# A change to a kernel

A Trainium2 kernel in raw Bass. Each change is traced through the code before it is run; then its result is given, and at the end why.

## The inputs

From the reference program:

~~~python
D_MODEL = 1024
BATCH = 1
SEQ = 256
DEPTH = 1
POOL_WINDOWS = (2, 4, 8, 16)
N_POOL_GROUPS = len(POOL_WINDOWS)
POOL_GROUP_DIM = D_MODEL // 8
POOL_WIDTH = N_POOL_GROUPS * POOL_GROUP_DIM
SSD_WIDTH = D_MODEL
SSD_HEAD_DIM = 64
SSD_HEADS = SSD_WIDTH // SSD_HEAD_DIM
SSD_GROUPS = 2
HEADS_PER_GROUP = SSD_HEADS // SSD_GROUPS
SSD_STATE = 128
SSD_CONV = 4
SSD_CHUNK = 128
CONV_DIM = SSD_WIDTH + 2 * SSD_GROUPS * SSD_STATE
MIX_WIDTH = POOL_WIDTH + SSD_WIDTH
IN_PROJ_DIM = POOL_WIDTH + SSD_WIDTH + CONV_DIM + SSD_HEADS
PEER_HEADS = 8
PEER_TOPK = 16
N_KEYS = 128
N_EXPERTS = N_KEYS * N_KEYS
D_KEY = 256
PEER_BLOCK = 128
N_MOD = 6
EPS = 1e-6
CHUNK = 64
LRU_WIDTH = D_MODEL
LRU_HEADS = 8
LRU_HEAD_DIM = LRU_WIDTH // LRU_HEADS
LRU_CONV = 4
LRU_C = 8.0
CONV_WIDTH = D_MODEL
CONV_GROUPS = 8
CONV_K = 3
N_BRANCHES = 2
IN_COLS = 2 * LRU_WIDTH + 3 * CONV_WIDTH + N_BRANCHES * D_MODEL
PEER_NKEYS = 128
PEER_N = PEER_NKEYS * PEER_NKEYS
PEER_DKEY = 256
def setup_inputs(seed=0):
    out = dict(first_inputs(seed))
    for name, value in second_inputs(seed + 1).items():
        if name != "x":
            out[name + "_2"] = value
    return out
def setup_inputs(seed=0):
    import zlib
    import numpy as np
    out = dict(_drawn_inputs(seed))
    spreads = {}
    factors = {'norm_mix': 2.856,
     'norm_ffn': 3.074,
     'pool_b': 3.633,
     'conv_b': 3.037,
     'ssd_norm': 3.465,
     'conv_a_b_2': 2.71,
     'b_a_2': 41.267,
     'b_x_2': 28.609,
     'final_g_2': 23.828,
     'd_skip': 19.202}
    for name, (base, spread) in spreads.items():
        noise = np.random.default_rng([zlib.crc32(name.encode()), seed]).standard_normal(out[name].shape)
        drawn = base * np.exp(spread * noise) if base else spread * noise
        out[name] = __import__('jax').numpy.asarray(drawn.astype(out[name].dtype))
    for name, factor in factors.items():
        out[name] = (out[name] * factor).astype(out[name].dtype)
    return out
~~~

## The kernel

This version passes the check below. Parts that the changes do not touch are left out, as marked.

~~~python
import numpy as np
import concourse.bass as bass
from concourse import mybir
from contextlib import ExitStack
P = 128
D = 1024
KC = D // P
T = 256
TT = T // P
POOL_W = (2, 4, 8, 16)
NPOOL = len(POOL_W)
UPAD = max(POOL_W)
# ... lines 13 to 20 left out
TAPS_B = 3
PH = 8
# ... lines 23 to 28 stand in the diff
LOWEST = -3.0e38
_COLS = [("c", 8), ("b_ada", 48), ("norm_mix", 8), ("norm_ffn", 8), ("pool_b", 4), ("pool_scale", 4),
# ... lines 31 to 39 left out
CIDENT, CONES, CMASK, CIOTA = 0, P, 2 * P, 3 * P
NCONST = 4 * P
def decoder_kernel(nc, A, out):
# ... lines 43 to 48 left out
    ds = bass.ds
    ctx = ExitStack()
    with ctx:
        def sb(name, shape, dt=fp32):
            return ctx.enter_context(nc.sbuf_tensor(name, shape, dt))
        sems = {}
        def S(name):
            if name not in sems:
                sems[name] = ctx.enter_context(nc.semaphore(name))
            return sems[name]
# ... lines 59 to 61 left out
        HC = KC // 2
        def normed(eng, tag, halves=2):
            eng.wait_ge(S("norm_done"), 2 * NORMED.index(tag) + halves)
        def split_ready(eng, tag, halves=2):
            eng.wait_ge(S("h_split"), 2 * SPLITS.index(tag) + halves)
# ... lines 67 to 73 left out
        ring_lo = sb("ring_lo", [P, RING, BLK], fp32r)
        arena = sb("arena", [P, 32768])
        wf = sb("wf", [P, 2, 512])
# ... lines 77 to 83 stand in the diff
        lru_s = sb("lru_s", [P, 8, 8])
        PS = [ctx.enter_context(nc.psum_tensor(f"ps{i}", [P, 512], fp32)) for i in range(8)]
# ... lines 86 to 88 left out
        iota = cst[:, CIOTA:CIOTA + P]
# ... lines 90 to 92 left out
        def region(at, *shape):
            n = int(np.prod(shape))
            v = arena[:, at:at + n]
            if len(shape) == 2:
                return v.rearrange("p (a b) -> p a b", b=shape[1])
            if len(shape) == 3:
                return v.rearrange("p (a b c) -> p a b c", b=shape[1], c=shape[2])
            return v
# ... lines 101 to 126 left out
        p_t = region(11808, NPOOL, T)
# ... lines 128 to 136 stand in the diff
        tv = region(22016, TT, PH, TOPK)
        tp = region(22272, TT, PH, TOPK).bitcast(u32)
        ab = region(22528, TT, 2, PH * TOPK).bitcast(u32)
        abf = region(23040, TT, 2, PH * TOPK)
        oh = region(24576, PH, TOPK, TOPK)
        pick = region(28672, TT, 3, PH * TOPK)
# ... lines 143 to 147 left out
        onehot = [[x_flat[:, (2 * k + half) * 512:(2 * k + half + 1) * 512] for half in range(2)] for k in range(2)]
        z_back = [x_flat[:, k * 512:(k + 1) * 512] for k in range(3)]
# ... lines 150 to 165 left out
        blocks = []
        def add(label, src, width=BLK, split=None):
            blocks.append((label, src, width, split))
# ... lines 169 to 175 stand in the diff
                mark("w_dt")
                add("w_in", A["w_dt"], KC * HEADS)
            add("w_in", A["w_in"][j], split="pool")
# ... lines 179 to 181 left out
        add("pool_w", A["pool_w"], NPOOL * P)
        mark("w_out")
        for m in range(KC):
# ... lines 185 to 191 stand in the diff
                add("wq", A[f"wq{l}"][j], split="dve")
            mark(f"keys{l}")
            for j in range(2):
# ... lines 195 to 201 stand in the diff
        for s in range(SECT * KC):
# ... lines 203 to 207 left out
            add("w_in2", A["w_in2"][s], split="pool")
        mark("w_out2")
# ... lines 210 to 235 stand in the diff
            return split_no[n] % RING
        def last_split(n):
# ... lines 238 to 244 stand in the diff
                if blocks[m][3]:
                    wait_parts(eng, m)
                else:
                    eng.wait_ge(S("block_used"), m + 1)
        def make_high(act, m, at=None):
            act.wait_ge(S(f"block_in{slot(m)}"), more_in(at) + 16 * (m // RING + 1))
            if at:
                act.wait_ge(S("block_used"), more(at) + (m - RING + 1))
            elif last_split(m) is not None:
                act.wait_ge(S("block_used"), last_split(m) + 1)
            nc.scalar.activation(ring_hi[:, part_slot(m), :], ring[:, slot(m), :],
                                 ACT.Copy).then_inc(S("high"), 1)
        def make_low(eng, ns, n, at=None):
# ... lines 258 to 264 stand in the diff
        @block.sync
        def _(sp):
            ADA_Q = 4
            def ada_load(s, k):
                buf = (ada_buf if s < 4 else ada_buf_late)[s % 2]
                w = KC * D // ADA_Q
                sp.dma_start(buf.rearrange("p c n -> p (c n)")[:, k * w:(k + 1) * w],
                             A["w_ada"][s][:, k * w:(k + 1) * w]).then_inc(S(f"ada_in{s % 2}_{k}"), 16)
            sp.dma_start(prm[:, :], A["prm"]).then_inc(S("prm_in"), 16)
            sp.dma_start(cst[:, :], A["cst"]).then_inc(S("cst_in"), 16)
            sp.dma_start(xT[:, :, :], A["xT"]).then_inc(S("x_in"), 16)
# ... lines 276 to 278 left out
            def load(n, src, width):
                wait_slot(sp, n)
                sp.dma_start(ring[:, slot(n), 0:width], src).then_inc(S(f"block_in{slot(n)}"), 16)
# ... lines 282 to 288 stand in the diff
                        src = A[f"{name}{l}"][i2]
# ... lines 290 to 347 stand in the diff
                label, src, width, _ = blocks[n]
                if label == "exp":
                    l = 0 if n == first["exp0"] else 1
                    experts(l)
                    n += 4 * PAIRS
                else:
                    load(n, src, width)
                    i = n - first["w_in"] - RING
                    if i == 0:
                        sp.dma_start(inv[:, :, :], A["inv"]).then_inc(S("inv_in"), 16)
                    if 0 <= i < 16 and i % 2 == 0:
                        if i % 8 == 0:
                            sp.wait_ge(S("ada_acc"), i // 8 + 1)
                        ada_load(2 + i // 8, i // 2 % 4)
                    if label == "pool_w":
                        sp.wait_ge(S("conv_ready"), 1)
                        sp.wait_ge(S("block_used"), first["w_dt"] + 1)
# ... lines 365 to 377 left out
        def _(pe):
# ... lines 379 to 501 left out
            for m in range(KC):
# ... lines 503 to 518 left out
                last.then_inc(S("block_used"), 1)
                if m == 5:
                    ada(4)
            def peer(l):
# ... lines 523 to 529 left out
                pe.wait_ge(S(f"q_evac{l}"), LISTS)
                for half in range(2):
                    n = first[f"keys{l}"] + half
                    full(pe, n)
                    for tt in range(TT):
                        for q in range(2):
                            for k in range(4):
                                i = half * 8 + q * 4 + k
                                last = mm(PS[(1 - tt) * 4 + half * 2 + q][:, k * P:(k + 1) * P],
                                          qT[:, i, tt * P:(tt + 1) * P],
                                          ring[:, slot(n), (i % 8) * P:(i % 8 + 1) * P], start=True, stop=True)
# ... lines 541 to 553 stand in the diff
                        if not (isinstance(it, int) and it == 0):
                            pe.wait_ge(S(f"g_evac{l}"), 2 * it + (half - 1))
                        for k in range(4):
                            last = mm(PS[half][:, k * P:(k + 1) * P], onehot[0][half][:, k * P:(k + 1) * P],
                                      onehot[1][half][:, k * P:(k + 1) * P], start=True, stop=True)
# ... lines 559 to 583 stand in the diff
                        wait_parts(pe, m + k, at)
                        for tt in range(TT):
                            a = k * T + tt * P
                            for f in range(2):
                                last = product(PS[tt * 2 + f][:, :],
                                               (w_hi[:, p % 2, a:a + P], w_lo[:, p % 2, a:a + P]),
# ... lines 590 to 625 stand in the diff
                        for k in range(4):
# ... lines 627 to 658 left out
        def _(act):
            A_ = nc.scalar.activation
# ... lines 661 to 732 left out
            A_(stT[:, 512:1024], PS[5][:, :], ACT.Copy).then_inc(S("st_ready"), 1)
            act.wait_ge(S("tok_ready"), 1)
            for h in range(HEADS):
# ... lines 736 to 739 left out
                A_(ecs[:, h % 2, :], PS[ROW_BANKS[h % 4]][:, CH:2 * CH], ACT.Exp).then_inc(S("ecs_ready"), 1)
# ... lines 741 to 745 left out
            def peer(l, x_sem):
                gelu = ACT.Gelu if l == 0 else ACT.Gelu_apprx_tanh
                norm_act(f"ffn{l}", xT[:, :, :], x_sem, (HC, KC), first_blocks=first[f"wq{l}"])
                split_h(f"ffn{l}", hT[:, :, :])
                def evac_q(j):
# ... lines 751 to 757 stand in the diff
                        for q in range(2):
                            i = half * 8 + q * 4
                            last = A_(sc[:, tt, i:i + 4, :],
# ... lines 761 to 769 stand in the diff
                        make_high(act, m + RING + k, at)
                    act.wait_ge(S("block_used"), more(at) + (m + 2))
# ... lines 772 to 777 stand in the diff
                    act.dma_start(dst, wf[:, p % 2, :]).then_inc(S(f"z_out{l}_{p % 2}"), 16)
                def gates(it):
                    for half in range(2):
                        act.wait_ge(S(f"g_ps{l}"), 2 * it + (half + 1))
                        t0 = it * 8 + half * 4
                        dst = G[:, :, t0:t0 + 4] if isinstance(it, int) else G[:, :, ds(t0, 4)]
# ... lines 784 to 855 stand in the diff
                            .then_inc(S(f"ytok_ready{l}"), 1)
# ... lines 857 to 861 left out
            A_(lru_s[:, 1, :], col("lam", 0, 8), ACT.Abs).then_inc(S("lam_abs"), 1)
            act.wait_ge(S("lam_abs"), 1)
            A_(lru_s[:, 1, :], lru_s[:, 1, :], ACT.Exp, scale=-1.0).then_inc(S("lam_exp"), 1)
            act.wait_ge(S("lam_1pe"), 1)
            A_(lru_s[:, 3, :], lru_s[:, 2, :], ACT.Ln).then_inc(S("lam_ln"), 1)
# ... lines 867 to 871 left out
            for s in range(SECT * KC):
                sec, j = s // KC, s % KC
                if s == 3 * KC:
                    for k in range(KC):
                        if k % 4 == 3:
                            act.wait_ge(S("block_used"), first["gates2"] + k // 4 + 1)
# ... lines 878 to 910 left out
        def _(dve):
            v = nc.vector
            counts = {}
            def link(ins, signal="dve_chain", by=1):
                counts[signal] = counts.get(signal, 0) + by
                ins.then_inc(S(signal), by)
                dve.wait_ge(S(signal), counts[signal])
            TTn, TS, STT = v.tensor_tensor, v.tensor_scalar, v.scalar_tensor_tensor
            def norm_dve(tag, src, dst, scale, shift=None):
                dve.wait_ge(S("rms"), NORMS.index(tag) + 1)
                link(v.reciprocal(rstd, rstd))
                for f in range(2):
                    half = range(f * HC, (f + 1) * HC)
# ... lines 924 to 930 left out
            def split_low(tag, src):
                for f in range(2):
                    half = slice(f * HC, (f + 1) * HC)
# ... lines 934 to 1045 left out
            for h in range(HEADS):
# ... lines 1047 to 1055 left out
                TTn(mdec[:, h % 2, :], dec[:, h % 2, :], cbt[:, g, :], ALU.mult).then_inc(S("mdec_ready"), 1)
# ... lines 1057 to 1061 left out
            dve.wait_ge(S("block_used"), first["pool_w"] + 1)
# ... lines 1063 to 1067 left out
            for m in range(KC):
# ... lines 1069 to 1071 left out
                dve.wait_ge(S("block_used"), first["w_out"] + 2 * m + 2)
# ... lines 1073 to 1093 stand in the diff
                norm_dve(f"ffn{l}", xT[:, :, :], hT[:, :, :], scale, shift)
                if l == 0:
                    ada_out(5)
# ... lines 1097 to 1229 stand in the diff
                        dve.wait_ge(S(f"yT_ps{l}"), q * 2 + tt + 1)
# ... lines 1231 to 1287 left out
            def merge(f):
                half = slice(f * HC, (f + 1) * HC)
# ... lines 1290 to 1306 left out
        def _(pool):
# ... lines 1308 to 1315 left out
            g_ = nc.gpsimd
            n = 0
            def link(ins):
                nonlocal n
                n += 1
                ins.then_inc(S("pool_chain"), 1)
                pool.wait_ge(S("pool_chain"), n)
            for g, w in enumerate(POOL_W):
                cur, half = u_pad[:, g, :], 0
                step = 1
                while step < w:
                    dst = p_sum[:, half, :]
                    link(g_.tensor_tensor(dst[:, UPAD:], cur[:, UPAD:], cur[:, UPAD - step:UPAD - step + T], ALU.add))
                    cur, half, step = dst, 1 - half, step * 2
# ... lines 1330 to 1334 left out
                    link(ins)
# ... lines 1336 to 1351 stand in the diff
            peer(1)
# ... lines 1353 to 1357 left out
def kernel(**inputs):
# ... lines 1359 to 1387 left out
    def down(t):
        return np.ascontiguousarray(t.reshape(NKEYS, NKEYS, KC, P).transpose(1, 3, 2, 0)).reshape(NKEYS, P, D)
    def up(t):
        return np.ascontiguousarray(t.reshape(NKEYS, NKEYS, D).transpose(1, 0, 2))
# ... lines 1392 to 1412 left out
    feed, A = {}, {}
    for name, a in arrays.items():
        a = np.ascontiguousarray(a)
        feed[f"in_{name}"] = a
        A[name] = nc.dram_tensor(f"in_{name}", a.shape, mybir.dt.from_np(a.dtype), kind="ExternalInput").ap()
    out = nc.dram_tensor("out", (P, KC, T), mybir.dt.float32, kind="ExternalOutput").ap()
    for name, shape in (("z0", (NKEYS // 2, P, 512)), ("z1", (NKEYS // 2, P, 512)), ("x_spill", (P, KC, T))):
        A[name] = nc.dram_tensor(f"kept_{name}", shape, mybir.dt.float32, kind="Internal").ap()
# ... lines 1421 to 1424 left out
~~~

## The check

Each version is built for the chip and then run in the instruction-level simulator with its race detector on. The run must end, and the outputs must be finite and agree with the reference within bounds. A version can fail by a data race, a semaphore race, a deadlock, NaN or inf, wrong values, a read of memory that it has not written, or a refusal by the build. The simulator fills memory that was never written with NaN and refuses most reads of bytes that still belong to an earlier tile.

## Change 1, to the kernel above

~~~diff
--- before.py
+++ after.py
@@ -23,6 +23,8 @@
 LISTS = 2 * PH
 TOPK = 16
 NKEYS = 128
+CROWN = 8
+NCAND = CROWN * TOPK + CROWN
 EPS = 1e-6
 RING = 3
 BLK = KC * P
@@ -77,7 +79,6 @@
         w_hi = sb("w_hi", [P, 2, 512], fp32r)
         w_lo = sb("w_lo", [P, 2, 512], fp32r)
         selT = sb("selT", [P, 3, T])
-        stage = sb("stage", [P, 3, 8])
         mod = sb("mod", [P, 48])
         cact = sb("cact", [P, 8])
         epsc = sb("epsc", [P, 1])
@@ -128,9 +129,9 @@
         qT = region(0, LISTS, T)
         sc = region(4096, TT, LISTS, NKEYS)
         sc2 = region(8192, TT, LISTS, NKEYS)
-        NC2 = TOPK * TOPK
-        cand = region(12288, TT, PH, NC2)
-        cand2 = region(16384, TT, PH, NC2)
+        cand = region(12288, TT, PH, NCAND)
+        cand2 = region(16384, TT, PH, NCAND)
+        past = region(23552, TT, PH * TOPK)
         vv = region(20480, TT, LISTS, TOPK)
         ii = region(20992, TT, LISTS, TOPK).bitcast(u32)
         iif = region(21504, TT, LISTS, TOPK)
@@ -169,7 +170,7 @@
         first = {}
         def mark(label):
             first[label] = len(blocks)
-        AHEAD, AHEAD_TOP = 36, 19
+        TOP = 35
         mark("w_in")
         for j in [*range(12, 24), *range(0, 12)]:
             if j == 0:
@@ -185,7 +186,7 @@
             add("w_out", A["w_out"][m][:, 0:BLK])
             add("w_out", A["w_out"][m][:, BLK:BLK + 4 * P], 4 * P)
         PAIRS = NKEYS // 2
-        TURNS = (PAIRS - AHEAD) // 2
+        NBACK = PAIRS - 2
         def peer_blocks(l):
             mark(f"wq{l}")
             for j in range(LISTS):
@@ -195,7 +196,7 @@
                 add("keys", A[f"keys{l}"][:, j * BLK:(j + 1) * BLK])
             mark(f"exp{l}")
             for i in range(4 * PAIRS):
-                add("exp", None, split="pool" if i < 2 * AHEAD + 2 else "dve")
+                add("exp", None, split="dve")
         peer_blocks(0)
         mark("w_in2")
         SECT = 7
@@ -210,26 +211,25 @@
         for m in range(KC):
             add("w_out2", A["w_out2"][m], split="dve")
         peer_blocks(1)
-        def down_ahead(l, p):
+        def down_block_no(l, p):
             return first[f"exp{l}"] + 2 * p
-        def up_ahead(l, p):
-            return first[f"exp{l}"] + 2 * AHEAD + 2 + 2 * p
-        def turn_block(l, s):
-            return first[f"exp{l}"] + 4 * AHEAD + 2 + 8 * s
+        def up_block_no(l, j):
+            return first[f"exp{l}"] + 2 * PAIRS + 2 * j
+        def pair_at(j):
+            return (j - 2) % PAIRS
         def more(at):
             return at[0] * at[1] if at else 0
         def more_in(at):
             return at[0] * (16 * at[1] // RING) if at else 0
+        def more_low(at):
+            return at[0] * (at[1] // RING) if at else 0
         def more_pairs(at):
             return 6 * at[0] if at else 0
-        split_no, low_no = [], []
-        seen = {"all": 0, "dve": 0, "pool": 0}
+        split_no = []
+        n_split = 0
         for _, _, _, who in blocks:
-            split_no.append(seen["all"])
-            low_no.append(seen[who] if who else None)
-            if who:
-                seen["all"] += 1
-                seen[who] += 1
+            split_no.append(n_split)
+            n_split += 1 if who else 0
         def slot(n):
             return n % RING
         def part_slot(n):
@@ -238,7 +238,7 @@
             before = [m for m in range(n) if blocks[m][3]]
             return before[-RING] if len(before) >= RING else None
         def wait_parts(eng, n, at=None):
-            eng.wait_ge(S(f"low_{blocks[n][3]}"), more(at) + (low_no[n] + 1))
+            eng.wait_ge(S(f"low{part_slot(n)}"), more_low(at) + (split_no[n] // RING + 1))
         def wait_slot(eng, n):
             m = n - RING
             if m >= 0:
@@ -258,7 +258,7 @@
             eng.wait_ge(S("high"), more(at) + (split_no[n] + 1))
             ns.tensor_tensor(ring_lo[:, part_slot(n), :], ring[:, slot(n), :],
                              ring_hi[:, part_slot(n), :].bitcast(fp32), ALU.subtract)\
-                .then_inc(S(f"low_{blocks[n][3]}"), 1)
+                .then_inc(S(f"low{part_slot(n)}"), 1)
         def full(eng, n):
             eng.wait_ge(S(f"block_in{slot(n)}"), 16 * (n // RING + 1))
         block = ctx.enter_context(nc.Block())
@@ -282,7 +282,7 @@
             def experts(l):
                 def table_load(name, i2, m, at=None):
                     if at:
-                        sp.wait_ge(S(f"low_{blocks[m - RING][3]}"), more(at) + (low_no[m - RING] + 1))
+                        wait_parts(sp, m - RING, at)
                         src = A[f"{name}{l}"][ds(i2, 1), :, :].rearrange("a p n -> (a p) n")
                     else:
                         wait_slot(sp, m)
@@ -290,58 +290,42 @@
                     sp.dma_start(ring[:, slot(m), :], src).then_inc(S(f"block_in{slot(m)}"), 16)
                 def down_loads(p, at=None):
                     for k in range(2):
-                        table_load("down", more(at) + (2 * p + k), down_ahead(l, p) + k, at)
+                        table_load("down", more(at) + (2 * p + k), down_block_no(l, p) + k, at)
+                def up_loads(j, at=None):
+                    for k in range(2):
+                        table_load("up", more(at) + (2 * pair_at(j) + k), up_block_no(l, j) + k, at)
+                def z_load(i, at=None):
+                    if i >= 3:
+                        sp.wait_ge(S(f"wf_ready{l}"), more_pairs(at) + i)
+                    src = A[f"z{l}"][ds(more_pairs(at) + i, 1), :, :].rearrange("a p n -> (a p) n") if at \
+                        else A[f"z{l}"][i]
+                    sp.dma_start(z_back[i % 3], src).then_inc(S(f"z_in{l}_{i % 3}"), 16)
                 for p in range(4):
                     down_loads(p)
-                with sp.Fori(0, 5) as q:
+                with sp.Fori(0, 9) as q:
                     for p in range(4, 10):
                         down_loads(p, (q, 12))
-                for p in range(34, AHEAD + 1):
+                for p in range(58, PAIRS - 2):
                     down_loads(p)
-                def z_load(p, at=None):
-                    if p >= 3:
-                        sp.wait_ge(S(f"wf_ready{l}"), more_pairs(at) + (p - 2))
-                    src = A[f"z{l}"][ds(more_pairs(at) + p, 1), :, :].rearrange("a p n -> (a p) n") if at \
-                        else A[f"z{l}"][p]
-                    sp.dma_start(z_back[p % 3], src).then_inc(S(f"z_in{l}_{p % 3}"), 16)
-                def up_loads(p, at=None):
-                    for k in range(2):
-                        table_load("up", more(at) + (2 * p + k), up_ahead(l, p) + k, at)
-                up_loads(0)
                 sp.wait_ge(S(f"g_ps{l}"), T // 4)
+                for i in range(3):
+                    sp.wait_ge(S(f"z_out{l}_{i % 2}"), 16 * (i // 2 + 1))
+                    z_load(i)
+                for p in range(PAIRS - 2, PAIRS):
+                    down_loads(p)
+                for j in range(3):
+                    up_loads(j)
                 for k in range(2):
-                    sp.wait_ge(S(f"z_out{l}_{k}"), 16 * (AHEAD_TOP // 2))
-                z_load(0)
-                z_load(1)
-                for p in range(1, 3):
-                    up_loads(p)
-                    z_load(p + 1)
-                with sp.Fori(0, 5) as q:
-                    for p in range(3, 9):
-                        up_loads(p, (q, 12))
-                        if p == 8:
-                            for k in range(2):
-                                sp.wait_ge(S(f"z_out{l}_{k}"), 16 * AHEAD // 2)
-                        z_load(p + 1, (q, 12))
-                for p in range(33, AHEAD):
-                    up_loads(p)
-                    if p + 1 < AHEAD:
-                        z_load(p + 1)
-                table = [("down", 2), ("down", 3), ("up", 0), ("up", 1), ("down", 4), ("down", 5), ("up", 2), ("up", 3)]
-                def turn_loads(s, q=None, rows=range(8)):
-                    for k, (name, add_i) in enumerate([table[r] for r in rows]):
-                        i2 = 2 * AHEAD + 4 * s + add_i
-                        table_load(name, 12 * q + i2 if q is not None else i2, turn_block(l, s) + k,
-                                   (q, 24) if q is not None else None)
-                turn_loads(0)
-                turn_loads(1)
-                with sp.Fori(0, 3) as q:
-                    for r in range(3):
-                        turn_loads(2 + r, q)
-                turn_loads(11)
-                turn_loads(12)
-                turn_loads(TURNS - 1, rows=(0, 1, 2, 3, 6, 7))
-                sp.wait_ge(S(f"wf_ready{l}"), AHEAD)
+                    sp.wait_ge(S(f"z_out{l}_{k}"), 16 * NBACK // 2)
+                with sp.Fori(0, 9) as q:
+                    for j in range(3, 9):
+                        up_loads(j, (q, 12))
+                        z_load(j, (q, 12))
+                for j in range(57, PAIRS):
+                    up_loads(j)
+                    if j < NBACK:
+                        z_load(j)
+                sp.wait_ge(S(f"wf_ready{l}"), PAIRS)
                 sp.dma_start(xT[:, :, :], A["x_spill"]).then_inc(S(f"x_back{l}"), 16)
             n = 0
             while n < len(blocks):
@@ -541,13 +525,13 @@
                     last.then_inc(S("block_used"), 1)
                 def down_block(m, p, k, at=None):
                     split_linear(m + k, PS[4 + p % 2][:, k * T:(k + 1) * T], at)
-                def down_ahead_pair(p, at=None, gate_turn=None):
+                def down_pair(p, at=None, gate_turn=None):
                     if p >= 2:
                         pe.wait_ge(S(f"act_done{l}"), more_pairs(at) + (p - 1))
                     for k in range(2):
                         if gate_turn is not None:
                             gates(gate_turn + k)
-                        down_block(down_ahead(l, p), p, k, at)
+                        down_block(down_block_no(l, p), p, k, at)
                 def gates(it):
                     for half in range(2):
                         pe.wait_ge(S(f"onehot{l}"), 2 * it + (half + 1))
@@ -559,25 +543,26 @@
                         last.then_inc(S(f"g_ps{l}"), 1)
                 pe.wait_ge(S(f"sc_ready{l}"), 1)
                 for p in range(6):
-                    down_ahead_pair(p)
-                with pe.Fori(0, 2) as q:
+                    down_pair(p)
+                with pe.Fori(0, 4) as q:
                     for p in range(6, 12):
-                        down_ahead_pair(p, (q, 12))
-                down_ahead_pair(AHEAD_TOP - 1)
+                        down_pair(p, (q, 12))
+                for p in range(30, TOP - 1):
+                    down_pair(p)
                 pe.wait_ge(S(f"sc_ready{l}"), 2)
                 for tt in range(TT):
                     pe.wait_ge(S(f"pick_ready{l}"), tt + 1)
                     for k in range(3):
                         last = nc.tensor.transpose(PS[2 + tt][:, k * P:(k + 1) * P], pick[:, tt, k, :], ident)
                     last.then_inc(S(f"pickT_ps{l}"), 1)
-                down_ahead_pair(AHEAD_TOP)
-                p0 = AHEAD_TOP + 1
-                for p in range(p0, p0 + 4):
-                    down_ahead_pair(p, None, 2 * (p - p0))
+                down_pair(TOP - 1)
+                for p in range(TOP, TOP + 4):
+                    down_pair(p, None, 2 * (p - TOP))
                 with pe.Fori(0, 2) as q:
-                    for p in range(p0 + 4, p0 + 10):
-                        down_ahead_pair(p, (q, 12), 12 * q + 2 * (p - p0))
-                down_ahead_pair(AHEAD)
+                    for p in range(TOP + 4, TOP + 10):
+                        down_pair(p, (q, 12), 12 * q + 2 * (p - TOP))
+                for p in range(TOP + 16, PAIRS):
+                    down_pair(p)
                 def up(m, p, at=None, start=False, stop=False):
                     pe.wait_ge(S(f"w_ready{l}"), more_pairs(at) + (p + 1))
                     for k in range(2):
@@ -590,36 +575,14 @@
                                                parts(m + k, f * 512, (f + 1) * 512),
                                                start and k == 0, stop and k == 1)
                         last.then_inc(S("block_used"), 1)
-                def down(m, p, at=None):
-                    pe.wait_ge(S(f"wf_ready{l}"), more_pairs(at) + (p - 1))
-                    for k in range(2):
-                        down_block(m, p, k, at)
                 pe.wait_ge(S(f"pickT_ready{l}"), TT)
                 pe.wait_ge(S(f"g_evac{l}"), T // 4)
-                for p in range(3):
-                    up(up_ahead(l, p), p, start=p == 0)
-                with pe.Fori(0, 5) as q:
-                    for p in range(3, 9):
-                        up(up_ahead(l, p), p, (q, 12))
-                for p in range(33, AHEAD):
-                    up(up_ahead(l, p), p)
-                def turn(s, at=None):
-                    m, p = turn_block(l, s), AHEAD + 2 * s
-                    down(m, p + 1, at)
-                    up(m + 2, p, at)
-                    down(m + 4, p + 2, at)
-                    up(m + 6, p + 1, at)
-                turn(0)
-                turn(1)
-                with pe.Fori(0, 3) as q:
-                    for r in range(3):
-                        turn(2 + r, (q, 24))
-                turn(11)
-                turn(12)
-                m = turn_block(l, TURNS - 1)
-                down(m, PAIRS - 1)
-                up(m + 2, PAIRS - 2)
-                up(m + 4, PAIRS - 1, stop=True)
+                for j in range(3):
+                    up(up_block_no(l, j), j, start=j == 0)
+                with pe.Fori(0, 10) as q:
+                    for j in range(3, 9):
+                        up(up_block_no(l, j), j, (q, 12))
+                up(up_block_no(l, PAIRS - 1), PAIRS - 1, stop=True)
                 for q in range(2):
                     for tt in range(TT):
                         pe.wait_ge(S(f"ytok_ready{l}"), 2 * q + tt + 1)
@@ -751,7 +714,7 @@
                     act.wait_ge(S("block_used"), first[f"wq{l}"] + j + 1)
                     A_(qT[:, j, :], PS[j % 4][:, 0:T], ACT.Copy).then_inc(S(f"q_evac{l}"), 1)
                 highs(first[f"wq{l}"], LISTS, evac_q)
-                make_high(act, down_ahead(l, 0))
+                make_high(act, down_block_no(l, 0))
                 for half in range(2):
                     act.wait_ge(S("block_used"), first[f"keys{l}"] + half + 1)
                     for tt in range(TT):
@@ -761,9 +724,9 @@
                                       PS[(1 - tt) * 4 + half * 2 + q][:, :].rearrange("p (a n) -> p a n", a=4),
                                       ACT.Copy)
                     last.then_inc(S(f"sc_ready{l}"), 1)
-                    make_high(act, down_ahead(l, 0) + 1 + half)
-                def ahead_pair(p, at=None, gate_turn=None):
-                    m = down_ahead(l, p)
+                    make_high(act, down_block_no(l, 0) + 1 + half)
+                def down_pair(p, at=None, gate_turn=None):
+                    m = down_block_no(l, p)
                     for k in range(2):
                         if gate_turn is not None:
                             gates(gate_turn + k)
@@ -772,6 +735,8 @@
                     if p >= 2:
                         act.wait_ge(S(f"z_out{l}_{p % 2}"), 8 * more_pairs(at) + 16 * (p // 2))
                     A_(wf[:, p % 2, :], PS[4 + p % 2][:, :], gelu).then_inc(S(f"act_done{l}"), 1)
+                    if p >= NBACK:
+                        return
                     act.wait_ge(S(f"act_done{l}"), more_pairs(at) + (p + 1))
                     dst = A[f"z{l}"][ds(more_pairs(at) + p, 1), :, :].rearrange("a p n -> (a p) n") if at \
                         else A[f"z{l}"][p]
@@ -784,72 +749,45 @@
                         A_(dst, PS[half][:, :].rearrange("p (t i) -> p i t", t=4), ACT.Copy)\
                             .then_inc(S(f"g_evac{l}"), 1)
                 for p in range(6):
-                    ahead_pair(p)
-                with act.Fori(0, 2) as q:
+                    down_pair(p)
+                with act.Fori(0, 4) as q:
                     for p in range(6, 12):
-                        ahead_pair(p, (q, 12))
+                        down_pair(p, (q, 12))
+                for p in range(30, TOP - 4):
+                    down_pair(p)
                 for tt in range(TT):
                     act.wait_ge(S(f"gate_sub{l}"), tt + 1)
                     A_(tv[:, tt, :, :], tv[:, tt, :, :], ACT.Exp).then_inc(S(f"gate_exp{l}"), 1)
-                ahead_pair(AHEAD_TOP - 1)
-                ahead_pair(AHEAD_TOP)
-                p0 = AHEAD_TOP + 1
-                for p in range(p0, p0 + 4):
-                    ahead_pair(p, None, 2 * (p - p0))
+                for p in range(TOP - 4, TOP):
+                    down_pair(p)
+                for p in range(TOP, TOP + 4):
+                    down_pair(p, None, 2 * (p - TOP))
                 with act.Fori(0, 2) as q:
-                    for p in range(p0 + 4, p0 + 10):
-                        ahead_pair(p, (q, 12), 12 * q + 2 * (p - p0))
+                    for p in range(TOP + 4, TOP + 10):
+                        down_pair(p, (q, 12), 12 * q + 2 * (p - TOP))
                 def weights_high(p, at=None, used=None):
                     act.wait_ge(S(f"wf_ready{l}"), more_pairs(at) + (p + 1))
                     if used is not None:
                         act.wait_ge(S("block_used"), more(at) + used)
                     A_(w_hi[:, p % 2, :], wf[:, p % 2, :], ACT.Copy).then_inc(S(f"w_high{l}"), 1)
-                def up_pair(p, at=None, following=True):
-                    m = up_ahead(l, p)
-                    if following:
-                        weights_high(p + 1, at, used=m)
-                    for k in range(2):
-                        make_high(act, m + RING + k, at)
-                def apply_gelu(m, p, at=None):
-                    act.wait_ge(S("block_used"), more(at) + (m + 2))
-                    A_(PS[4 + p % 2][:, :], PS[4 + p % 2][:, :], gelu).then_inc(S(f"act_done{l}"), 1)
-                m = down_ahead(l, AHEAD)
+                def up_pair(j, at=None):
+                    m = up_block_no(l, j)
+                    weights_high(j + 1, at, used=m)
+                    make_high(act, m + RING, at)
+                    if j < PAIRS - 2:
+                        make_high(act, m + RING + 1, at)
+                for p in range(TOP + 16, PAIRS - 1):
+                    down_pair(p)
                 weights_high(0)
-                make_high(act, m + RING)
-                make_high(act, m + RING + 1)
-                apply_gelu(m, AHEAD)
-                for p in range(3):
-                    up_pair(p)
-                with act.Fori(0, 5) as q:
-                    for p in range(3, 9):
-                        up_pair(p, (q, 12))
-                for p in range(33, AHEAD):
-                    up_pair(p, following=p + 1 < AHEAD)
-                def turn(s, at=None):
-                    m, p = turn_block(l, s), AHEAD + 2 * s
-                    make_high(act, m + 3, at)
-                    make_high(act, m + 4, at)
-                    apply_gelu(m, p + 1, at)
-                    make_high(act, m + 5, at)
-                    weights_high(p + 1, at)
-                    if s == TURNS - 1:
-                        return
-                    for k in (6, 7, 8):
-                        make_high(act, m + k, at)
-                    apply_gelu(m + 4, p + 2, at)
-                    make_high(act, m + 9, at)
-                    weights_high(p + 2, at)
-                    make_high(act, m + 10, at)
-                weights_high(AHEAD)
-                turn(0)
-                turn(1)
-                with act.Fori(0, 3) as q:
-                    for r in range(3):
-                        turn(2 + r, (q, 24))
-                turn(11)
-                turn(12)
-                turn(TURNS - 1)
-                act.wait_ge(S("block_used"), turn_block(l, TURNS - 1) + 6)
+                down_pair(PAIRS - 1)
+                for j in range(3):
+                    up_pair(j)
+                with act.Fori(0, 9) as q:
+                    for j in range(3, 9):
+                        up_pair(j, (q, 12))
+                for j in range(57, PAIRS - 1):
+                    up_pair(j)
+                act.wait_ge(S("block_used"), up_block_no(l, PAIRS))
                 for f in range(2):
                     for tt in range(TT):
                         A_(ytok[:, tt, f * 512:(f + 1) * 512], PS[tt * 2 + f][:, :], ACT.Copy)\
@@ -1073,21 +1011,27 @@
                 STT(xT[:, m, :], PS[m % 4][:, 0:T], mod[:, 2 * KC + m:2 * KC + m + 1], xT[:, m, :],
                     ALU.mult, ALU.add).then_inc(S("w_out_evac"), 1)
             dve.wait_ge(S("w_out_evac"), KC)
-            def top16(src, src2, vals, idx, rows, finish):
+            LOW_EVERY = 1.5
+            def top16(src, src2, vals, idx, rows, each, pace):
                 for r in rows:
                     last = v.max(vals(r)[:, 0:8], src(r))
+                    pace(each)
                 link(last)
                 for r in rows:
                     last = v.max_index(idx(r)[:, 0:8], vals(r)[:, 0:8], src(r))
+                    pace(each)
                 for r in rows:
                     last = v.match_replace(src2(r), vals(r)[:, 0:8], src(r), LOWEST)
+                    pace(each)
                 link(last)
                 for r in rows:
                     last = v.max(vals(r)[:, 8:16], src2(r))
+                    pace(each)
                 link(last)
                 for r in rows:
                     last = v.max_index(idx(r)[:, 8:16], vals(r)[:, 8:16], src2(r))
-                link(last, finish)
+                    pace(each)
+                link(last)
             def peer(l, scale, shift):
                 for j in range(RING):
                     make_low(dve, v, first[f"wq{l}"] + j)
@@ -1097,133 +1041,132 @@
                 split_low(f"ffn{l}", hT[:, :, :])
                 for j in range(RING, LISTS):
                     make_low(dve, v, first[f"wq{l}"] + j)
+                lows = 0
+                spent = 0.0
+                def low(n):
+                    make_low(dve, v, n)
+                def lows_to(count):
+                    nonlocal lows
+                    assert lows <= count
+                    while lows < count:
+                        low(down_block_no(l, 0) + lows)
+                        lows += 1
+                def pace(us):
+                    nonlocal spent
+                    spent += us
+                    if spent >= LOW_EVERY:
+                        spent -= LOW_EVERY
+                        lows_to(lows + 1)
+                lows_to(2)
                 dve.wait_ge(S(f"sc_ready{l}"), 2)
+                lows_to(3)
                 for tt in range(TT):
                     top16(lambda r: sc[:, tt, r, :], lambda r: sc2[:, tt, r, :], lambda r: vv[:, tt, r, :],
-                          lambda r: ii[:, tt, r, :], range(LISTS), "dve_chain")
+                          lambda r: ii[:, tt, r, :], range(LISTS), 0.26, pace)
                     link(v.tensor_copy(iif[:, tt, :, :], ii[:, tt, :, :]))
                     v4 = vv[:, tt, :, :].rearrange("p (h s) k -> p h s k", s=2)
-                    for h in range(PH):
-                        last = TTn(cand[:, tt, h, :].rearrange("p (a b) -> p a b", a=TOPK),
-                                   v4[:, h, 0, :][:, :, None].to_broadcast([P, TOPK, TOPK]),
-                                   v4[:, h, 1, :][:, None, :].to_broadcast([P, TOPK, TOPK]), ALU.add)
-                    link(last)
+                    TTn(cand[:, tt, :, 0:CROWN * TOPK].rearrange("p h (a b) -> p h a b", a=CROWN),
+                        v4[:, :, 0, 0:CROWN][:, :, :, None].to_broadcast([P, PH, CROWN, TOPK]),
+                        v4[:, :, 1, :][:, :, None, :].to_broadcast([P, PH, CROWN, TOPK]), ALU.add)
+                    link(TTn(cand[:, tt, :, CROWN * TOPK:], v4[:, :, 0, CROWN:],
+                             v4[:, :, 1, 0:1].to_broadcast([P, PH, CROWN]), ALU.add))
+                    pace(1.7)
                     top16(lambda r: cand[:, tt, r, :], lambda r: cand2[:, tt, r, :], lambda r: tv[:, tt, r, :],
-                          lambda r: tp[:, tt, r, :], range(PH), "dve_chain")
+                          lambda r: tp[:, tt, r, :], range(PH), 0.3, pace)
+                    link(TTn(pick[:, tt, 2, :].rearrange("p (h k) -> p h k", h=PH), tv[:, tt, :, :],
+                             tv[:, tt, :, 0:1].to_broadcast([P, PH, TOPK]), ALU.subtract))
+                    assert lows <= 2 * (TOP - 4) + RING
+                    link(v.tensor_copy(tv[:, tt, :, :], pick[:, tt, 2, :].rearrange("p (h k) -> p h k", h=PH)),
+                         f"gate_sub{l}")
+                    pace(0.7)
+                for tt in range(TT):
                     pos = tp[:, tt, :, :].rearrange("p h k -> p (h k)")
                     TS(ab[:, tt, 0, :], pos, 4, None, ALU.logical_shift_right)
-                    link(TS(ab[:, tt, 1, :], pos, TOPK - 1, None, ALU.bitwise_and))
+                    TS(ab[:, tt, 1, :], pos, TOPK - 1, None, ALU.bitwise_and)
+                    link(TS(past[:, tt, :], pos, -float(CROWN * TOPK), 0.0, ALU.add, ALU.max))
                     link(v.tensor_copy(abf[:, tt, :, :], ab[:, tt, :, :]))
-                    link(TTn(pick[:, tt, 2, :].rearrange("p (h k) -> p h k", h=PH), tv[:, tt, :, :],
-                             tv[:, tt, :, 0:1].to_broadcast([P, PH, TOPK]), ALU.subtract))
-                    link(v.tensor_copy(tv[:, tt, :, :], pick[:, tt, 2, :].rearrange("p (h k) -> p h k", h=PH)),
-                         f"gate_sub{l}")
+                    TTn(abf[:, tt, 0, :], abf[:, tt, 0, :], past[:, tt, :], ALU.add)
+                    link(TTn(abf[:, tt, 1, :], abf[:, tt, 1, :], past[:, tt, :], ALU.subtract))
+                    pace(1.4)
                     i4 = iif[:, tt, :, :].rearrange("p (h s) k -> p h s k", s=2)
                     for s in range(2):
                         rk = abf[:, tt, s, :]
                         link(TTn(oh[:, :, :, :].rearrange("p h k a -> p (h k) a"),
                                  rk[:, :, None].to_broadcast([P, PH * TOPK, TOPK]),
                                  iota[:, None, 0:TOPK].to_broadcast([P, PH * TOPK, TOPK]), ALU.is_equal))
-                        for h in range(PH):
-                            last = TTn(oh[:, h, :, :], oh[:, h, :, :],
-                                       i4[:, h, s, :][:, None, :].to_broadcast([P, TOPK, TOPK]), ALU.mult)
-                        link(last)
+                        pace(2.3)
+                        link(TTn(oh[:, :, :, :], oh[:, :, :, :],
+                                 i4[:, :, s, :][:, :, None, :].to_broadcast([P, PH, TOPK, TOPK]), ALU.mult))
+                        pace(2.3)
                         link(v.tensor_reduce(pick[:, tt, s, :], oh[:, :, :, :].rearrange("p h k a -> p (h k) a"),
                                              AX.X, ALU.add))
+                        pace(2.3)
+                lows_to(max(lows, 2 * (TOP - 4)))
                 for tt in range(TT):
                     dve.wait_ge(S(f"gate_exp{l}"), tt + 1)
                     link(v.tensor_reduce(gsum[:, tt, :, 0], tv[:, tt, :, :], AX.X, ALU.add))
                     link(v.reciprocal(grec[:, tt, :, :], gsum[:, tt, :, :]))
                     link(TTn(pick[:, tt, 2, :].rearrange("p (h k) -> p h k", h=PH), tv[:, tt, :, :],
                              grec[:, tt, :, :].to_broadcast([P, PH, TOPK]), ALU.mult), f"pick_ready{l}")
+                lows_to(2 * TOP)
                 for tt in range(TT):
                     dve.wait_ge(S(f"pickT_ps{l}"), tt + 1)
                     link(v.tensor_copy(selT[:, :, tt * P:(tt + 1) * P],
                                        PS[2 + tt][:, 0:3 * P].rearrange("p (a t) -> p a t", a=3)), f"pickT_ready{l}")
-                def gates(it, is_first):
-                    src = selT[:, :, 0:8] if is_first else selT[:, :, ds(it * 8, 8)]
-                    if not is_first:
-                        dve.wait_ge(S(f"onehot{l}"), 2 * it)
-                    v.tensor_copy(stage[:, :, :], src).then_inc(S(f"stage{l}"), 1)
-                    dve.wait_ge(S(f"stage{l}"), it + 1)
+                def gates(it):
                     for half in range(2):
-                        if not is_first:
+                        if it > 0:
                             dve.wait_ge(S(f"g_ps{l}"), 2 * it + (half - 1))
                         for k in range(4):
-                            t = half * 4 + k
-                            TS(onehot[0][half][:, k * P:(k + 1) * P], iota, stage[:, 0, t:t + 1], None,
+                            t = it * 8 + half * 4 + k
+                            TS(onehot[0][half][:, k * P:(k + 1) * P], iota, selT[:, 0, t:t + 1], None,
                                ALU.is_equal)
-                            last = TS(onehot[1][half][:, k * P:(k + 1) * P], iota, stage[:, 1, t:t + 1],
-                                      stage[:, 2, t:t + 1], ALU.is_equal, ALU.mult)
+                            last = TS(onehot[1][half][:, k * P:(k + 1) * P], iota, selT[:, 1, t:t + 1],
+                                      selT[:, 2, t:t + 1], ALU.is_equal, ALU.mult)
                         last.then_inc(S(f"onehot{l}"), 1)
                 dve.wait_ge(S(f"x_out{l}"), 16)
-                gates(0, True)
-                with dve.Fori(1, T // 8) as it:
-                    gates(it, False)
-                def low(m, at=None):
-                    make_low(dve, v, m, at)
-                def weigh(p, src, at=None):
-                    i2 = 2 * more_pairs(at) + 2 * p
+                for it in range(T // 8):
+                    gates(it)
+                    lows_to(2 * TOP + it + 1)
+                lows_to(2 * PAIRS)
+                def weigh(j, src, at=None):
+                    i2 = 2 * more_pairs(at) + 2 * pair_at(j)
                     g2 = G[:, ds(i2, 2), :] if at else G[:, i2:i2 + 2, :]
-                    TTn(wf[:, p % 2, :].rearrange("p (i t) -> p i t", i=2),
+                    TTn(wf[:, j % 2, :].rearrange("p (i t) -> p i t", i=2),
                         src.rearrange("p (i t) -> p i t", i=2), g2, ALU.mult).then_inc(S(f"wf_ready{l}"), 1)
-                def weigh_back(p, at=None):
+                def weigh_kept(j):
+                    dve.wait_ge(S(f"act_done{l}"), NBACK + j + 1)
+                    weigh(j, wf[:, j % 2, :])
+                def weigh_back(j, at=None):
                     in_loop = 32 * at[0] if at else 0
-                    dve.wait_ge(S(f"z_in{l}_{p % 3}"), in_loop + 16 * (p // 3 + 1))
-                    weigh(p, z_back[p % 3], at)
-                def weigh_bank(p, at=None):
-                    dve.wait_ge(S(f"act_done{l}"), more_pairs(at) + (p + 1))
-                    weigh(p, PS[4 + p % 2][:, :], at)
+                    dve.wait_ge(S(f"z_in{l}_{(j - 2) % 3}"), in_loop + 16 * ((j - 2) // 3 + 1))
+                    weigh(j, z_back[(j - 2) % 3], at)
                 def weights_low(p, at=None):
                     dve.wait_ge(S(f"w_high{l}"), more_pairs(at) + (p + 1))
                     TTn(w_lo[:, p % 2, :], wf[:, p % 2, :], w_hi[:, p % 2, :].bitcast(fp32), ALU.subtract)\
                         .then_inc(S(f"w_ready{l}"), 1)
+                def up_pair(j, at=None):
+                    m = up_block_no(l, j)
+                    if j == 0:
+                        weigh_kept(1)
+                    else:
+                        weigh_back(j + 1, at)
+                    weights_low(j + 1, at)
+                    make_low(dve, v, m + RING, at)
+                    if j < PAIRS - 2:
+                        make_low(dve, v, m + RING + 1, at)
                 dve.wait_ge(S(f"g_evac{l}"), T // 4)
-                dve.wait_ge(S(f"z_out{l}_0"), 16 * AHEAD // 2)
-                weigh_back(0)
+                weigh_kept(0)
                 weights_low(0)
                 for k in range(RING):
-                    low(up_ahead(l, 0) + k)
-                dve.wait_ge(S(f"z_out{l}_1"), 16 * AHEAD // 2)
-                def up_pair(p, at=None, following=True):
-                    m = up_ahead(l, p)
-                    if following:
-                        weigh_back(p + 1, at)
-                        weights_low(p + 1, at)
-                    low(m + RING, at)
-                    low(m + RING + 1, at)
-                for p in range(3):
-                    up_pair(p)
-                with dve.Fori(0, 5) as q:
-                    for p in range(3, 9):
-                        up_pair(p, (q, 12))
-                for p in range(33, AHEAD):
-                    up_pair(p, following=p + 1 < AHEAD)
-                def turn(s, at=None):
-                    m, p = turn_block(l, s), AHEAD + 2 * s
-                    low(m + 3, at)
-                    low(m + 4, at)
-                    weigh_bank(p + 1, at)
-                    low(m + 5, at)
-                    weights_low(p + 1, at)
-                    if s == TURNS - 1:
-                        return
-                    for k in (6, 7, 8):
-                        low(m + k, at)
-                    weigh_bank(p + 2, at)
-                    low(m + 9, at)
-                    weights_low(p + 2, at)
-                    low(m + 10, at)
-                weigh_bank(AHEAD)
-                weights_low(AHEAD)
-                turn(0)
-                turn(1)
-                with dve.Fori(0, 3) as q:
-                    for r in range(3):
-                        turn(2 + r, (q, 24))
-                turn(11)
-                turn(12)
-                turn(TURNS - 1)
+                    low(up_block_no(l, 0) + k)
+                for j in range(3):
+                    up_pair(j)
+                with dve.Fori(0, 9) as q:
+                    for j in range(3, 9):
+                        up_pair(j, (q, 12))
+                for j in range(57, PAIRS - 1):
+                    up_pair(j)
                 dve.wait_ge(S(f"x_back{l}"), 16)
                 for q in range(2):
                     for tt in range(TT):
@@ -1336,16 +1279,6 @@
             def peer(l):
                 normed(pool, f"ffn{l}")
                 pool.dma_start(A["x_spill"], xT[:, :, :]).then_inc(S(f"x_out{l}"), 16)
-                for p in range(4):
-                    for k in range(2):
-                        make_low(pool, g_, down_ahead(l, p) + k)
-                with pool.Fori(0, 5) as q:
-                    for p in range(4, 10):
-                        for k in range(2):
-                            make_low(pool, g_, down_ahead(l, p) + k, (q, 12))
-                for p in range(34, AHEAD + 1):
-                    for k in range(2):
-                        make_low(pool, g_, down_ahead(l, p) + k)
             peer(0)
             for s in range(SECT * KC):
                 make_low(pool, nc.gpsimd, (first["w_in2"] if s < 3 * KC else first["w_in2b"] - 3 * KC) + s)
~~~

### Trace

1. Hunks in order.
 - CROWN=8, NCAND=136; `stage` removed.
 - `cand`/`cand2` shrink; `past` is new at 23552.
 - AHEAD becomes TOP=35, NBACK=62; all "exp" splits go to dve.
 - Block numbering: 128 down blocks, then 128 up blocks; `pair_at(j)`.
 - `low_dve`/`low_pool` become `low{part_slot}` with `more_low`.
 - SP: downs through pair 61, z loads 0..2, down pairs 62 and 63, then ups with z.
 - PE: 64 down pairs, 32 gate turns, 64 up pairs; turns removed.
 - ACT: pairs 62 and 63 stay in `wf`, not stored to z.
 - DVE: paced lows, merged broadcasts, candidate decoding, unrolled gates from `selT`, new `weigh` sources.
 - Pool: its expert lows are removed.

2. Regions. `cand` takes 2·8·136 = 2176 words, 12288..14464; `cand2` 16384..18560. `abf` ends at 23040+512 = 23552; `past` is 23552..23808; `oh` starts at 24576. The hidden lines 143 to 147 may place `gsum`/`grec`, but those are written only after every read of `past`. No printed overlap.

3. Does the reduced candidate set lose a winner? Lists are sorted. With 0-based (a,b), a top-16 sum needs (a+1)(b+1) ≤ 16; for a ≥ 8 only b = 0 remains. The set is a<8 with all b, plus a=8..15 with b=0. Decode of pos=128+j: shift gives 8, mask gives j, `past` = j, so a=8+j, b=0. For pos<128 `past` is 0. Each dependent read follows a `link`, and values are far below 2^24. Correct.

4. Operand shapes. `cand[:, tt, :, 0:128]` as [P,8,8,16] and the `oh` multiply as [P,8,16,16] have three free dimensions. The Trainium skill's DVE state page names tensor_tensor's layout as three 3-D patterns, with partitions counted separately according to its SBUF page. All operands are in SBUF starting at partition 0. Legal. `selT[:, 0, t:t+1]` is a [P,1] fp32 scalar, and its copy is completed through `pickT_ready`.

5. Can `low{slot}` be incremented out of order by Pool and DVE? Split block n increments after `high` n; `make_high` waits `block_used` ≥ last_split+1; PE increments that only after `wait_parts` on split block n-3, which has the same slot. So increment k+1 follows increment k whichever engine makes it. Loop step: 12 blocks over 3 slots gives 4 per trip, which is `more_low`. Block_in gives 16·12//3 = 64. Both hold.

6. Start of experts. DVE `lows_to(2)` precedes its wait `sc_ready ≥ 2`. Low 1 needs high 1, which ACT issues after the half-0 evacuation, before half 1. Load of exp1 waits keys0 used; no dependence on DVE there. Low 2 needs high 2, issued after half 1, and stands after the wait. PE's first pair uses banks 4 and 5, covered by `sc_ready ≥ 1` (half 0 uses banks 4,5,0,1). Closes.

7. Pace count. One tt: 80·0.26 + 1.7 + 40·0.3 + 0.7 = 35.2. Two: 70.4, so 46 lows, total 49, residue 1.4. The assertion `lows <= 65` holds. Second phase: seven pace calls per tt of 1.4 or 2.3, each emitting one (the first reaches 2.8): 14 lows, total 63. `lows_to(max(63, 62))` adds none; `lows_to(70)` is legal.

8. Cycle between DVE, ACT and PE? ACT before its Exp finishes pair 30, making highs 0..64, and needs block_used for blocks 60 and 61, hence 62 lows. DVE has emitted `gate_sub` twice and 63 lows before waiting `gate_exp`. Lows 63..69 need high 69, made in ACT pair 33 after block 66 is used; PE's blocks 0..66 need only lows at or before 66. PE reaches the transposes after pair 33 (low 67), before which DVE has issued `pick_ready`. Closes.

9. `pace` can put a low between `last` and `link(last)`. The increment is attached to the producing instruction, and the wait comes after. The low waits only on highs covered in step 8. Whether the builder accepts the late attachment is not shown by any printed line; it remains a small risk, not evidence of a fault.

10. Gates. it=0: onehots 1,2; then low 70. PE pair 35 does gates(0), block 70, gates(1), block 71. DVE gates(1) waits g_ps 1 and 2, given by gates(0). ACT evacuates gates(0), then makes high 73, which needs block 70 used. Middle, it=12: DVE's `g_ps` waits are 23 and 24; DVE then issues low 82, whose high was made three turns earlier. Last, it=31: low 101; g_ps reaches 64. Pairs 35..50 cover 4+12=16 pairs, 32 turns. `G` values land after all pick reads, since PE transposes preceded; DVE then reads only `selT`.

11. Down tail. SP has loaded to block 123, waits g_ps ≥ 64 (PE pair 50, block 101 at most), so it can pass. z_load(0..2) overwrites the onehot area after all its matmuls. Waits on z_out are 16,16,32; each parity has one store in flight because ACT waits for p-2. Later both wait 16·31=496, exactly 31 stores each.

12. Kept pairs. ACT pair 62 makes highs 127 and 128; high 128 needs load 128 (after low 125) and block 125 used. Its gelu gives act_done 63. DVE finishes `lows_to(128)`, then weighs `wf[0]`. ACT `weights_high(0)` waits wf_ready 1, then pair 63 makes highs 129 and 130. PE pair 63 needs act_done ≥ 62, so there is no circle. DVE lows 128..130 use those highs. `wf` reuse waited on stores 60 and 61.

13. Up loop. j=0 and 1 use pairs 62 and 63; j=2 uses z0. SP up_loads(3) needs lows of up blocks 3 and 4, wait: blocks 6 and 7 replace up blocks 3 and 4, lowered in DVE up_pair(0). z_load(3) waits wf_ready 3, i.e. weigh(2), which read z_back[0]. Low of up block 6 in up_pair(1) needs up_loads(3), issued before that z_load. Middle q=4, j=5: z index 29, wait wf_ready 29, z_in step 32 per trip for two loads per residue. Table row is 12q+2·3; G index agrees. Last: SP j=57..63, z loads to 61, weighed at j=63. ACT and DVE j=62 prepare only up block 127. PE: 3+60+1=64.

14. Reuse of `w_hi`/`w_lo`: `weights_high(j+1)` waits block_used ≥ m, so pair j-1 is finished; `weights_low` follows w_high. `wf[(j+1)%2]` was last read by high and low of j-1, both complete since DVE waited w_high. Banks 0..3 were emptied by g_evac and pickT_ready. x_back waits wf_ready 64, after every z_back read.

15. Pool's next lows, for w_in2, wait on `high` counts reached only after the expert blocks. `block_used` for ACT's final evacuation is first+256, matching 128+128 blocks.

16. No fault is established. The riskiest new access is the in-place weighing of unstored pair 62 in `wf[0]`, closed by `act_done` ≥ NBACK+j+1 and by ACT's z_out wait before its gelu. Unseen users of removed names cannot be judged. The forecast is a pass.

Verdict before the run: it passes the check (chance of passing: 85 in 100).

### Result

The version passed the check. It also gave the right result on a Trainium2 chip.

## Why change 1 passed

A near version deadlocked:

~~~text
DeadlockException: Deadlock detected!
simulate(): machine quiescent with 55 timeline(s) still parked — deadlock:
  core 0 I-10953: parked on SemWait { wait: SyncWait { sync_type: semaphore, id: 111, ant_name: Some("block_in0"), wait_mode: sem_ge_imm, wait_value: Some(688), wait_reg: None }, receive_overhead_ns: 4 }
  core 0 I-14508: parked on SemWait { wait: SyncWait { sync_type: semaphore, id: 210, ant_name: Some("gate_exp0"), wait_mode: sem_ge_imm, wait_value: Some(1), wait_reg: None }, receive_overhead_ns: 7 }
[cut]
~~~

From that version to this one:

~~~diff
--- before.py
+++ after.py
@@ -754,10 +754,10 @@
                     for p in range(6, 12):
                         down_pair(p, (q, 12))
-                for p in range(30, TOP - 2):
+                for p in range(30, TOP - 4):
                     down_pair(p)
                 for tt in range(TT):
                     act.wait_ge(S(f"gate_sub{l}"), tt + 1)
                     A_(tv[:, tt, :, :], tv[:, tt, :, :], ACT.Exp).then_inc(S(f"gate_exp{l}"), 1)
-                for p in range(TOP - 2, TOP):
+                for p in range(TOP - 4, TOP):
                     down_pair(p)
                 for p in range(TOP, TOP + 4):
~~~

The weakest place is the handover between ACT's softmax Exp and DVE's paced lows. The rule comes from the code. DVE issues `gate_sub`, brings its lows to 63 (3 + 46 + 14, and `lows_to(max(lows, 2 * (TOP - 4)))` adds none), then waits for `gate_exp`. ACT may therefore finish, before its Exp, only pairs that 63 lows can carry. With `for p in range(30, TOP - 4)` it finishes pair 30. That pair needs expert blocks up to 61, so 62 lows, and the Exp follows.

The near version ran to `TOP - 2`, so pairs 31 and 32 came before the Exp. Pair 31 makes the high of expert block 66. Its load waits in `table_load` for the low of block 63, the 64th low, and DVE would make that only after `gate_exp`.

The message fits. `gate_exp0` at 1 is DVE's wait. `block_in0` at 688 is 16·43, the 43rd load of slot 0, which is block 126. With expert blocks likely starting at 60, that is expert block 66, likely ACT's `make_high`. The later `lows_to(2 * TOP)` is safe because pairs 31 to 34 follow the Exp on ACT.

The trace in hindsight. The forecast was right. Step 8, with the count of 63 in step 7, decided it and names the exact margin that the near version broke. Step 6 is false in "PE's first pair uses banks 4 and 5": pair 0 uses only bank 4, through `PS[4 + p % 2]`. In step 14 the low of pair j-1 is also covered by the `high` wait in `make_low` for up block 2j+1, whose high needs up block 2j-2 used, and hence `w_ready`. The pass settles step 9's doubt about a late increment. Step 2 rested on left-out lines for `gsum` and `grec`.

To carry over. When one in-order engine paces work for another and both exchange a result midway, count the items issued before each engine's wait and compare that with what the other must consume before its signal; here 63 lows against the 62 that pair 30 needs and the 64 that pair 31 needs.
